# A change to a kernel

A Trainium2 kernel in raw Bass. Each change is traced through the code before it is run; then its result is given, and at the end why.

## The inputs

From the reference program:

~~~python
D_MODEL = 2048
BATCH = 1
SEQ = 256
DEPTH = 1
ATTN_HEAD_DIM = 128
ATTN_HEADS = D_MODEL // ATTN_HEAD_DIM
ATTN_WIDTH = ATTN_HEADS * ATTN_HEAD_DIM
MOBA_BLOCK = 256
MOBA_TOPK = 3
QUERY_CHUNK = 32
SSM_EXPAND = 2
SSM_INNER = SSM_EXPAND * D_MODEL
SSM_HEAD_DIM = 64
SSM_HEADS = SSM_INNER // SSM_HEAD_DIM
SSM_GROUPS = 8
SSM_STATE = 128
SSM_CONV = 4
SSM_CHUNK = 128
SSM_CONV_DIM = SSM_INNER + 2 * SSM_GROUPS * SSM_STATE
N_BRANCHES = 2
D_FF = 4 * D_MODEL
IN_SPLITS = (ATTN_WIDTH, ATTN_WIDTH, ATTN_WIDTH, SSM_INNER, SSM_CONV_DIM, SSM_HEADS, N_BRANCHES * D_MODEL)
IN_COLS = 3 * ATTN_WIDTH + SSM_INNER + SSM_CONV_DIM + SSM_HEADS + N_BRANCHES * D_MODEL
EPS = 1e-6
NEG_INF = -1e30
kernel_name = "hybrid_moba_ssd_gated_block"
_drawn_inputs = setup_inputs
def setup_inputs(seed: int = 0) -> dict:
    key = jax.random.key(seed)
    ks = jax.random.split(key, 18)
    f32 = jnp.float32
    def normal(k, shape, scale):
        return jax.random.normal(k, shape, f32) * scale
    x = normal(ks[0], (BATCH, SEQ, D_MODEL), 1.0)
    mix_norm_w = 1.0 + normal(ks[1], (DEPTH, D_MODEL), 0.02)
    w_in = normal(ks[2], (DEPTH, D_MODEL, IN_COLS), D_MODEL ** -0.5)
    q_norm_w = 1.0 + normal(ks[3], (DEPTH, ATTN_HEAD_DIM), 0.02)
    k_norm_w = 1.0 + normal(ks[4], (DEPTH, ATTN_HEAD_DIM), 0.02)
    conv_w = normal(ks[5], (DEPTH, SSM_CONV, SSM_CONV_DIM), SSM_CONV ** -0.5)
    conv_b = normal(ks[6], (DEPTH, SSM_CONV_DIM), 0.01)
    dt0 = jnp.exp(jax.random.uniform(ks[7], (DEPTH, SSM_HEADS), f32, math.log(1e-3), math.log(1e-1)))
    dt_bias = dt0 + jnp.log(-jnp.expm1(-dt0))
    a_log = jnp.log(jax.random.uniform(ks[8], (DEPTH, SSM_HEADS), f32, 1.0, 16.0))
    d_skip = 1.0 + normal(ks[9], (DEPTH, SSM_HEADS), 0.02)
    ssm_norm_w = 1.0 + normal(ks[10], (DEPTH, SSM_INNER), 0.02)
    w_attn_out = normal(ks[11], (DEPTH, ATTN_WIDTH, D_MODEL), ATTN_WIDTH ** -0.5)
    w_ssm_out = normal(ks[12], (DEPTH, SSM_INNER, D_MODEL), SSM_INNER ** -0.5)
    w_out = normal(ks[13], (DEPTH, D_MODEL, D_MODEL), D_MODEL ** -0.5)
    mlp_norm_w = 1.0 + normal(ks[14], (DEPTH, D_MODEL), 0.02)
    w_up = normal(ks[15], (DEPTH, D_MODEL, D_FF), D_MODEL ** -0.5)
    w_down = normal(ks[16], (DEPTH, D_FF, D_MODEL), D_FF ** -0.5)
    return {"x": x, "mix_norm_w": mix_norm_w, "w_in": w_in, "q_norm_w": q_norm_w, "k_norm_w": k_norm_w,
            "conv_w": conv_w, "conv_b": conv_b, "dt_bias": dt_bias, "a_log": a_log, "d_skip": d_skip,
            "ssm_norm_w": ssm_norm_w, "w_attn_out": w_attn_out, "w_ssm_out": w_ssm_out, "w_out": w_out,
            "mlp_norm_w": mlp_norm_w, "w_up": w_up, "w_down": w_down}
def setup_inputs(seed=0):
    import zlib
    import numpy as np
    out = dict(_drawn_inputs(seed))
    spreads = {}
    factors = {'mix_norm_w': 3.267,
     'q_norm_w': 8.0,
     'k_norm_w': 8.0,
     'conv_b': 7.886,
     'd_skip': 200.0,
     'ssm_norm_w': 16.128,
     'mlp_norm_w': 10.126}
    for name, (base, spread) in spreads.items():
        noise = np.random.default_rng([zlib.crc32(name.encode()), seed]).standard_normal(out[name].shape)
        drawn = base * np.exp(spread * noise) if base else spread * noise
        out[name] = __import__('jax').numpy.asarray(drawn.astype(out[name].dtype))
    for name, factor in factors.items():
        out[name] = (out[name] * factor).astype(out[name].dtype)
    return out
~~~

## The kernel

This version passes the check below. Parts that the changes do not touch are left out, as marked.

~~~python
import concourse.bass as bass
from concourse import mybir
from contextlib import ExitStack
D = 2048
T = 256
P = 128
NTOK = T // P
HD = 128
NH = D // HD
INNER = 2 * D
SHD = 64
SNH = INNER // SHD
# ... lines 13 to 22 left out
COLS = 512
KT = D // P
UK = 2
US = KT // UK
SLOTS = 4
LEAD = 3
XLEAD = 2
B_QKV = 0
# ... lines 31 to 36 left out
def build(nc, x, mix_norm_w, w_in, q_norm_w, k_norm_w, conv_w, conv_b, dt_bias, a_log, d_skip, ssm_norm_w,
# ... lines 38 to 47 left out
    with ctx:
        BASE = 16512
        KB = 1024
        at = {"RAW": 0, "HI": 16 * KB, "LO": 32 * KB, "A": 48 * KB, "B": 80 * KB, "C": 112 * KB, "D": 144 * KB,
              "E": 164 * KB, "W": 180 * KB}
        def sb(name, region, off, shape, dt=f32):
            return nc.alloc_sbuf_tensor_at(name, shape, dt, offset=BASE + at[region] + off)
        raw = [sb(f"raw{s}", "RAW", 4096 * s, [P, UK, COLS]) for s in range(SLOTS)]
        whi = [sb(f"whi{s}", "HI", 4096 * s, [P, UK, COLS], f32r) for s in range(SLOTS)]
        wlo = [sb(f"wlo{s}", "LO", 4096 * s, [P, UK, COLS], f32r) for s in range(SLOTS)]
        xT_hi = sb("xT_hi", "A", 0, [P, KT, T], f32r)
        xT_lo = sb("xT_lo", "A", 16 * KB, [P, KT, T], f32r)
        gT_hi = sb("gT_hi", "A", 0, [P, KT, T], f32r)
        gT_lo = sb("gT_lo", "A", 16 * KB, [P, KT, T], f32r)
        aT_hi = sb("aT_hi", "B", 0, [P, KT, T], f32r)
        aT_lo = sb("aT_lo", "B", 16 * KB, [P, KT, T], f32r)
        sT_lo = sb("sT_lo", "B", 0, [P, 2 * KT, T], f32r)
        hT_hi = sb("hT_hi", "B", 0, [P, KT, T], f32r)
        hT_lo = sb("hT_lo", "B", 16 * KB, [P, KT, T], f32r)
        q_st = sb("q_st", "C", 0, [P, NTOK, COLS])
        k_st = sb("k_st", "C", 4 * KB, [P, NTOK, COLS])
        v_st = sb("v_st", "C", 8 * KB, [P, NTOK, COLS])
        sq = sb("sq", "C", 12 * KB, [P, 8, HD])
        qT = sb("qT", "C", 16 * KB, [P, 4, T])
        kT = sb("kT", "C", 20 * KB, [P, 4, T])
        prob = sb("prob", "C", 24 * KB, [P, 3 * P])
        probT = sb("probT", "C", 24 * KB + 1536, [P, 3 * P])
        dist = sb("dist", "C", 24 * KB + 3072, [P, 3 * P])
        dist_i = sb("dist_i", "C", 24 * KB + 4608, [P, 3 * P], i32)
# ... lines 77 to 79 left out
        fT_lo = sb("fT_lo", "C", 16 * KB, [P, KT, T], f32r)
        dtw = sb("dtw", "D", 0, [P, KT, SNH])
        dtw_hl = sb("dtw_hl", "D", 4 * KB, [P, KT, 2 * SNH], f32r)
        prow = sb("prow", "D", 12 * KB, [P, 4, P])
        BT = sb("BT", "D", 0, [P, GROUPS, T])
        CT = sb("CT", "D", 8 * KB, [P, GROUPS, T])
        sgate = sb("sgate", "D", 0, [P, NTOK, D])
        x_in = sb("x_in", "E", 0, [P, NTOK, D])
        c_st = [sb(f"c_st{i}", "E", 4 * KB * i, [P, NTOK, COLS]) for i in range(2)]
        cacc = sb("cacc", "E", 8 * KB, [P, 4, T])
        cT = sb("cT", "E", 12 * KB, [P, 4, T])
        merged = sb("merged", "E", 0, [P, NTOK, D])
        h = sb("h", "E", 0, [P, NTOK, D])
        arow = sb("arow", "W", 8 * KB, [P, HG, P])
        M = sb("M", "W", 0, [P, HG, P])
        zs = sb("zs", "W", 4 * KB, [P, NTOK, COLS])
        xf = sb("xf", "W", 12 * KB, [P, HG, SHD])
        xd = sb("xd", "W", 14 * KB, [P, HG, SHD])
        yoff = sb("yoff", "W", 16 * KB, [P, HG, SHD])
        BTg = sb("BTg", "W", 18 * KB, [P, T])
        CTg = sb("CTg", "W", 19 * KB, [P, T])
        cb01 = sb("cb01", "W", 20 * KB, [P, P])
        cbm = sb("cbm", "W", 20 * KB + 512, [P, P])
# ... lines 103 to 108 stand in the diff
        woff = [21 * KB]
        def small(name, shape, dt=f32):
            n = 4
            for s in shape[1:]:
                n *= s
            t = sb(name, "W", woff[0], shape, dt)
            woff[0] += -(-n // 32) * 32
            return t
        ident = small("ident", [P, P])
        tri = small("tri", [P, P])
        strict = small("strict", [P, P])
        tri_mid = sb("tri_mid", "W", 13 * KB, [P, P])
# ... lines 121 to 137 left out
        acumT = sb("acumT", "W", 12 * KB, [P, T])
# ... lines 139 to 146 left out
        hss = small("hss", [P, NTOK, 4])
        hs2 = small("hs2", [P, 2])
        rstd2 = small("rstd2", [P, 2])
        assert BASE + at["W"] + woff[0] <= 229344, (woff[0], 229344 - BASE - at["W"])
# ... lines 151 to 156 stand in the diff
            return ctx.enter_context(nc.semaphore(name))
        raw_in = [sem(f"raw_in{s}") for s in range(SLOTS)]
        half_in = sem("half_in")
        half_hi = sem("half_hi")
        half_lo = sem("half_lo")
        hi_ready = sem("hi_ready")
        lo_ready = sem("lo_ready")
        unit_used = sem("unit_used")
        set_free = [sem(f"set_free{k}") for k in range(3)]
        x_loaded = [sem(f"x_loaded{c}") for c in range(5)]
# ... lines 167 to 172 stand in the diff
        mix_T = sem("mix_T")
        mix_ready = sem("mix_ready")
        par_T = sem("par_T")
        par_ready = sem("par_ready")
        x_T = sem("x_T")
        xT_hi_done = sem("xT_hi_done")
        xT_lo_done = sem("xT_lo_done")
# ... lines 180 to 280 left out
        def _(sp):
            def load_block(b, w, row0, col0):
                for s in range(SLOTS if isinstance(b, int) and b == 0 else 0, US):
                    sp.wait_ge(lo_ready, US * b + s - SLOTS + 1)
# ... lines 285 to 288 left out
            for kk in range(UK):
                sp.dma_start(raw[0][:, kk, :], w_in[kk * P:(kk + 1) * P, Q0:Q0 + COLS]) \
                    .then_inc((half_in, raw_in[0])[kk], 16)
# ... lines 292 to 298 left out
            load_block(B_QKV, w_in, 0, Q0)
            load_block(B_QKV + 1, w_in, 0, K0)
            load_block(B_QKV + 2, w_in, 0, V0)
# ... lines 302 to 305 left out
            with sp.Fori(1, 4) as g:
                load_block(B_QKV + 3 * g, w_in, 0, Q0 + g * COLS)
                load_block(B_QKV + 3 * g + 1, w_in, 0, K0 + g * COLS)
                load_block(B_QKV + 3 * g + 2, w_in, 0, V0 + g * COLS)
# ... lines 310 to 355 left out
        def _(pe):
            mm = nc.tensor.matmul
            def transpose(dst, src):
                return nc.tensor.transpose(dst, src, ident[:, :])
            def first_unit(hi, lo):
# ... lines 361 to 374 stand in the diff
                    pe.wait_ge(set_free[k], uses)
                for s in range(from_unit, US):
                    if ready:
                        ready(s)
                    pe.wait_ge(hi_ready, US * b + s + 1)
                    pe.wait_ge(lo_ready, US * b + s + 1)
                    sl = s % SLOTS
                    for t in range(NTOK):
                        for kk in range(UK):
                            kt = kt0 + s * UK + kk
                            dst = SETS[k][t][:, :]
                            xh = hi[:, kt, t * P:(t + 1) * P]
                            xl = lo[:, kt, t * P:(t + 1) * P]
                            mm(dst, xh, whi[sl][:, kk, :], start=(s == 0 and kk == 0), stop=False)
                            mm(dst, xh, wlo[sl][:, kk, :], start=False, stop=False)
                            last = mm(dst, xl, whi[sl][:, kk, :], start=False, stop=(s == US - 1 and kk == UK - 1))
                        if first and t == 0 and s == US - 1:
                            last.then_inc(first, 1)
                    last.then_inc(unit_used, 1)
                    for f in (after or {}).get(s, ()):
# ... lines 395 to 421 stand in the diff
                    if later(n):
                        pe.wait_ge(probT_ready, n)
                    transpose(ps[7][:, P:2 * P], prob[:, 0:P])
                    transpose(ps[7][:, 2 * P:3 * P], prob[:, P:2 * P])
                    transpose(ps[7][:, 0:P], prob[:, 2 * P:3 * P]).then_inc(p_T, 1)
                return f
            def at_pv(n, hh, g):
                def f():
# ... lines 430 to 433 left out
                    mm(ps[6][:, 0:T], v_st[:, 0, hh * HD:(hh + 1) * HD], probT[:, 0:T], start=True, stop=False)
                    mm(ps[6][:, P:T], v_st[:, 1, hh * HD:(hh + 1) * HD], probT[:, T:T + P], start=False,
# ... lines 436 to 448 left out
            def at_scores(n, hh):
                def f():
                    if later(n):
                        pe.wait_ge(aT_lo_done, n)
                    mm(ps[6][:, 0:T], qT[:, hh, P:T], kT[:, hh, :], start=True, stop=True)
                    mm(ps[6][:, T:T + P], qT[:, hh, 0:P], kT[:, hh, 0:P], start=True, stop=True).then_inc(scores, 1)
                return f
            def qk_transposes(g):
                def f():
                    for i, (st, (ba, bb)) in enumerate(((q_st, SETS[0]), (k_st, SETS[1]))):
                        pe.wait_ge(qk_normed, 2 * g + i + 1)
                        pe.wait_ge(set_free[i], g + 1)
                        for hh in range(4):
                            for t in range(NTOK):
                                o = (hh % 2) * T + t * P
                                last = transpose((ba, bb)[hh // 2][:, o:o + P], st[:, t, hh * HD:(hh + 1) * HD])
                        last.then_inc(qk_T, 1)
                return f
            def par_transposes():
                pe.wait_ge(par_loaded, 16 * 7)
                pe.wait_ge(xT_lo_done, 6)
                nc.tensor.transpose(ps[4][:, 0:CW_C - MLP_C], prow[0:CW_C - MLP_C, 0, :],
                                    ident[0:CW_C - MLP_C, 0:CW_C - MLP_C])
                for i in range(2):
                    last = nc.tensor.transpose(ps[4][:, 128 * (i + 1):128 * (i + 1) + 96], prow[0:96, 1 + i, :],
                                               ident[0:96, 0:96])
                last.then_inc(par_T, 1)
            def dt_matmuls():
                pe.wait_ge(dtw_hi_done, 1)
                pe.wait_ge(dtw_lo_done, 1)
                mm(ps[6][:, 0:T], dtw_hl[:, 0, :], xT_hi[:, 0, :], start=True, stop=False)
                for kt in range(KT):
                    mm(ps[6][0:SNH, 0:T], dtw_hl[:, kt, 0:SNH], xT_lo[:, kt, :], start=False, stop=False)
                for kt in range(1, KT):
                    last = mm(ps[6][:, 0:T], dtw_hl[:, kt, :], xT_hi[:, kt, :], start=False, stop=(kt == KT - 1))
                last.then_inc(dt_mm, 1)
            def dt_transposes():
                pe.wait_ge(dtT_ready, 1)
                for t in range(NTOK):
                    last = transpose(ps[7][:, t * P:(t + 1) * P], dtT[:, t * P:(t + 1) * P])
                last.then_inc(dt_back, 1)
            def decay_matmuls():
                pe.wait_ge(dt_ready, 1)
                pe.wait_ge(mid_ready, 1)
                mm(ps[6][:, 0:SNH], strict[:, :], la[:, 0, :], start=True, stop=True)
                mm(ps[6][:, SNH:2 * SNH], tri[:, :], la[:, 1, :], start=True, stop=True)
                for c in range(NTOK):
                    mm(ps[6][:, (c + 2) * SNH:(c + 3) * SNH], tri_mid[:, :], la[:, c, :], start=True, stop=True)
                for c in range(NTOK):
                    last = mm(ps[6][0:SNH, T + c * P:T + (c + 1) * P], la[:, c, :], tri_mid[:, :], start=True,
                              stop=True)
                last.then_inc(dec_mm, 1)
            pe.wait_ge(mix_ready, 1)
            first_unit(xT_hi, xT_lo)
            x_transposes(XLEAD)()
            a = {s: [x_transposes(XLEAD + s)] for s in range(1, US - XLEAD)}
            a[6] = [par_transposes]
            stream(B_QKV, 0, 0, xT_hi, xT_lo, ready=lambda s: pe.wait_ge(xT_lo_done, 2 * s + 2), after=a, from_unit=1)
            stream(B_QKV + 1, 1, 0, xT_hi, xT_lo, after={0: [dt_matmuls], 1: [dt_transposes]})
            pe.wait_ge(par_ready, 1)
            stream(B_QKV + 2, 2, 0, xT_hi, xT_lo, after={1: [decay_matmuls], 4: [qk_transposes(0)]})
            pe.wait_ge(dec_exp, 1)
            def qkv_group(g):
# ... lines 512 to 514 left out
                stream(B_QKV + 3 * g, 0, g, xT_hi, xT_lo, after=a[0])
# ... lines 516 to 521 left out
            def conv_T(m, i, staged, backs):
                def f():
# ... lines 524 to 530 left out
                    for c in range(4):
                        for t in range(NTOK):
                            o = (c % 2) * T + t * P
                            last = transpose(ps[4 + c // 2][:, o:o + P], c_st[i][:, t, c * P:(c + 1) * P])
                    last.then_inc(c_T, 1)
                return f
            def conv_back(m, src):
                def f():
                    pe.wait_ge(c_silu, m + 1)
                    for t in range(NTOK):
                        for c in range(4):
                            last = transpose(ps[4 + t][:, c * P:(c + 1) * P], src[:, c, t * P:(t + 1) * P])
                    last.then_inc(c_back, 1)
# ... lines 544 to 563 left out
                def f():
                    pe.wait_ge(xf_ready, n)
                    pe.wait_ge(cb01_ready, g + 1)
                    if later(g):
                        pe.wait_ge(yo_done, g)
                    mm(ps[7][:, :], cb01[:, :], xd[:, :, :].rearrange("p h d -> p (h d)"), start=True,
                       stop=True).then_inc(off_mm, 1)
                return f
            def ssd_y(n, c, g):
                def f():
# ... lines 574 to 577 left out
                    for hh in range(HG):
                        last = mm(ps[6][:, hh * SHD:(hh + 1) * SHD], M[:, hh, :], xf[:, hh, :], start=True,
                                  stop=True)
                    last.then_inc(y_mm, 1)
# ... lines 582 to 605 left out
            def y_transposes(G, i):
                def f():
                    pe.wait_ge(y_copied, G + 1)
                    for c in range(4):
                        for t in range(NTOK):
                            o = (c % 2) * T + t * P
                            last = transpose(ps[4 + 2 * i + c // 2][:, o:o + P], y_st[i][:, t, c * P:(c + 1) * P])
                    last.then_inc(y_T, 1)
                return f
            with pe.Fori(0, 2) as i:
                for k in range(2):
                    jb = 2 * i + k
                    G = 2 * jb
                    stream(B_GATE + jb, k, 18 + i, xT_hi, xT_lo,
                           after={2: [y_transposes(G, 0)], 6: [y_transposes(G + 1, 1)]})
            def m_transposes(j):
                def f():
# ... lines 623 to 625 left out
                    for c in range(4):
                        for t in range(NTOK):
                            o = (c % 2) * T + t * P
                            last = transpose(ps[4 + c // 2][:, o:o + P], m_st[:, t, c * P:(c + 1) * P])
                    last.then_inc(m_T, 1)
# ... lines 631 to 639 left out
            def h_transposes(j):
                def f():
# ... lines 642 to 647 left out
                    for c in range(4):
                        for t in range(NTOK):
                            o = (c % 2) * T + t * P
                            last = transpose(ps[ba + c // 2][:, o:o + P],
                                             h[:, t, j * COLS + c * P:j * COLS + (c + 1) * P])
                    last.then_inc(h_T, 1)
# ... lines 654 to 662 left out
            def r_transposes(q, u):
                def f():
# ... lines 665 to 669 left out
                    for c in range(4):
                        for t in range(NTOK):
                            o = (c % 2) * T + t * P
                            last = transpose(ps[ba + c // 2][:, o:o + P], r_st[:, t, c * P:(c + 1) * P])
                    last.then_inc(r_T, 1)
# ... lines 675 to 700 left out
        def _(act):
            A = nc.scalar.activation
            def split(b, s):
                if s >= US:
                    b, s = b + 1, s - US
                act.wait_ge(raw_in[s % SLOTS], 16 * ((US // SLOTS) * b + s // SLOTS + 1))
# ... lines 707 to 714 stand in the diff
                        f()
            def block_done(b):
                act.wait_ge(unit_used, US * b + US)
            for c in range(2):
# ... lines 719 to 721 left out
            act.wait_ge(const_ready, 1)
            act.wait_ge(const_ready, 1)
            A(gss[:, :], ident[:, 0:2], ACT.Copy)
            act.wait_ge(mix_T, 1)
# ... lines 726 to 741 stand in the diff
            for i in range(1, LEAD):
                split(0, i)
            def x_squares():
                for t in range(NTOK):
                    A(xjunk[t][:, :], x_in[:, t, :], ACT.Square, accum_out=xss[:, t:t + 1]).then_inc(xsq_done, 1)
            def dtw_round():
                act.wait_ge(dtw_loaded, 16)
                A(dtw_hl[:, :, 0:SNH], dtw[:, :, :], ACT.Copy).then_inc(dtw_hi_done, 1)
            def par_copy():
                act.wait_ge(par_T, 1)
                A(par[:, MLP_C:CW_C], ps[4][:, 0:CW_C - MLP_C], ACT.Copy)
                A(par[:, CW_C:CW_C + 96], ps[4][:, 128:224], ACT.Copy)
                A(par[:, CW_C + 96:NPAR], ps[4][:, 256:352], ACT.Copy).then_inc(par_ready, 1)
            def evac_qk(g, i, st):
                def f():
                    block_done(B_QKV + 3 * g + i)
# ... lines 758 to 761 left out
                    A(st[:, 0, :], SETS[i][0][:, :], ACT.Copy, scale=rstd1[:, 0:1])
                    A(st[:, 1, :], SETS[i][1][:, :], ACT.Copy, scale=rstd1[:, 1:2]).then_inc(set_free[i], 1)
                return f
            def evac_v(g):
                def f():
                    block_done(B_QKV + 3 * g + 2)
                    if later(g):
                        act.wait_ge(pv, 4 * g)
                    A(v_st[:, 0, :], SETS[2][0][:, :], ACT.Copy, scale=rstd1[:, 0:1])
                    A(v_st[:, 1, :], SETS[2][1][:, :], ACT.Copy, scale=rstd1[:, 1:2]).then_inc(set_free[2], 1)
                return f
            def evac_qkT(g):
                def f():
                    for i, (dst, w) in enumerate(((qT, QN_C), (kT, KN_C))):
# ... lines 776 to 779 left out
                        A(dst[:, 0:2, :], heads(SETS[i][0][:, :], 2), ACT.Copy, scale=par[:, w:w + 1])
                        A(dst[:, 2:4, :], heads(SETS[i][1][:, :], 2), ACT.Copy, scale=par[:, w:w + 1]) \
# ... lines 782 to 784 left out
                def f():
                    act.wait_ge(maxed, 2 * n + 2)
                    if later(n):
                        act.wait_ge(normed, 2 * n)
                    A(prob[:, 0:T], prob[:, 0:T], ACT.Exp, bias=negmax[:, 0:1], accum_out=psum_[:, 0:1])
                    A(prob[:, T:T + P], prob[:, T:T + P], ACT.Exp, bias=negmax[:, 1:2],
                      accum_out=psum_[:, 1:2]).then_inc(expd, 1)
                return f
            def at_copy(n):
                def f():
                    act.wait_ge(p_T, n + 1)
                    if later(n):
                        act.wait_ge(pv, n)
                    A(probT[:, :], ps[7][:, 0:3 * P], ACT.Copy).then_inc(probT_ready, 1)
                return f
            def at_hi(n):
                def f():
                    act.wait_ge(pv, n + 1)
                    A(aT_hi[:, bass.ds(n, 1), :].rearrange("p a t -> p (a t)"), ps[6][:, 0:T], ACT.Copy) \
                        .then_inc(aT_hi_done, 1)
# ... lines 805 to 814 left out
            def dt_chain():
                act.wait_ge(dt_back, 1)
                act.wait_ge(rstd1_ready, 1)
                for t in range(NTOK):
                    A(dts[0][:, t, :], ps[7][:, t * P:t * P + SNH], ACT.Copy, scale=rstd1[:, t:t + 1])
                    i = A(dts[6][:, t, :], ps[7][:, t * P + SNH:(t + 1) * P], ACT.Copy, scale=rstd1[:, t:t + 1])
# ... lines 821 to 827 left out
            def dtT_copy():
                act.wait_ge(dt_mm, 1)
                A(dtT[:, :], ps[6][:, 0:T], ACT.Copy).then_inc(dtT_ready, 1)
            def dec_chain():
                act.wait_ge(dec_mm, 1)
                A(acum[:, :, :].rearrange("p c h -> p (c h)"), ps[6][:, 2 * SNH:4 * SNH], ACT.Copy)
                A(acumT[0:SNH, :], ps[6][0:SNH, T:2 * T], ACT.Copy)
                A(dtd[:, :], ps[6][:, 0:SNH], ACT.Exp)
                A(eac[:, :], ps[6][:, SNH:2 * SNH], ACT.Exp).then_inc(dec_exp, 1)
# ... lines 837 to 847 stand in the diff
                a = attention(4 * g - 4)
                steps(B_QKV + 3 * g, add(a[0], 7, evac_qk(g, 0, q_st)))
                steps(B_QKV + 3 * g + 1, add(a[1], 7, evac_qk(g, 1, k_st)))
                a[2].setdefault(4, []).insert(0, evac_qkT(g))
                steps(B_QKV + 3 * g + 2, add(a[2], 7, evac_v(g)))
# ... lines 853 to 855 left out
            def conv_evac(m, k, i):
                def f():
                    block_done(B_CONV + m)
                    if not (isinstance(m, int) and m < 2):
                        act.wait_ge(c_T, m - 1)
                    A(c_st[i][:, 0, :], SETS[k][0][:, :], ACT.Copy, scale=rstd1[:, 0:1])
                    A(c_st[i][:, 1, :], SETS[k][1][:, :], ACT.Copy, scale=rstd1[:, 1:2]).then_inc(set_free[k], 1)
# ... lines 863 to 875 left out
            def conv_silu(m, dst):
                def f():
                    act.wait_ge(c_tap, 12 * m + 12)
                    A(dst, cacc[:, :, :], ACT.Silu).then_inc(c_silu, 1)
                return f
            def conv_out(m):
                def f():
                    g = m - 4
                    act.wait_ge(c_back, g + 1)
                    A(xs[:, bass.ds(g, 1), 0, :].rearrange("p a n -> p (a n)"), ps[4][:, :], ACT.Copy)
                    A(xs[:, bass.ds(g, 1), 1, :].rearrange("p a n -> p (a n)"), ps[5][:, :], ACT.Copy) \
                        .then_inc(c_out, 1)
                return f
            def conv_work(m, dst, kind, evac_f, more=None):
                d = dict(more or {})
                add(d, 1, conv_first(m))
                add(d, 4, conv_silu(m, dst))
# ... lines 893 to 908 left out
                def f():
                    act.wait_ge(seg_done, n + 1)
                    A(M[:, :, :], M[:, :, :], ACT.Exp).then_inc(dec_done, 1)
                return f
            def z_sigmoid(b, g):
                def f():
                    block_done(b)
                    if later(g):
                        act.wait_ge(yz_done, g)
                        act.wait_ge(ysq_done, 2 * g)
                    for t in range(NTOK):
                        A(zs[:, t, :], SETS[0][t][:, :], ACT.Sigmoid, scale=rstd1[:, t:t + 1]).then_inc(z_sig, 1)
                return f
            def agate(b, j):
                def f():
                    block_done(b)
                    for t in range(NTOK):
                        i = A(merged[:, t, bass.ds(j * COLS, COLS)], SETS[1][t][:, :], ACT.Sigmoid,
                              scale=rstd1[:, t:t + 1])
                    i.then_inc(set_free[1], 1)
                return f
            def y_squares(g):
                def f():
                    act.wait_ge(yz_done, g + 1)
                    if later(g):
                        act.wait_ge(yrs_done, g)
                    for t in range(NTOK):
                        A(zs[:, t, :], xs[:, bass.ds(g, 1), t, :].rearrange("p a n -> p (a n)"), ACT.Square,
                          accum_out=gss[:, t:t + 1]).then_inc(ysq_done, 1)
# ... lines 938 to 954 left out
                def f():
                    block_done(b)
                    for t in range(NTOK):
                        i = A(sgate[:, t, bass.ds(j * COLS, COLS)], SETS[k][t][:, :], ACT.Sigmoid,
                              scale=rstd1[:, t:t + 1])
                    i.then_inc(set_free[k], 1)
                return f
            def s_hi(G, i):
                def f():
                    act.wait_ge(y_T, G + 1)
                    for c in range(4):
                        A(sT_hi[:, bass.ds(4 * G + c, 1), :].rearrange("p a t -> p (a t)"),
                          ps[4 + 2 * i + c // 2][:, (c % 2) * T:(c % 2 + 1) * T], ACT.Copy,
                          scale=sw[i][:, c:c + 1]).then_inc(sT_hi_done, 1)
# ... lines 969 to 974 left out
            def half_evac(j):
                def f():
                    block_done(B_SSM + 2 * j)
                    if later(j):
                        act.wait_ge(m_step, 3 * j)
                    for t in range(NTOK):
                        i = A(s_half[:, t, :], SETS[0][t][:, :], ACT.Copy)
                    i.then_inc(set_free[0], 1)
                return f
            def g_hi(j):
                def f():
                    act.wait_ge(m_T, j + 1)
                    for i in range(2):
                        A(gT_hi[:, bass.ds(4 * j + 2 * i, 2), :], heads(ps[4 + i][:, :], 2), ACT.Copy) \
                            .then_inc(gT_hi_done, 1)
# ... lines 990 to 999 left out
                def f():
                    act.wait_ge(set_free[j % 2], 25 + j // 2)
                    act.wait_ge(h_sq, 2 * j)
                    for t in range(NTOK):
                        A(zs[:, t, :], h[:, t, j * COLS:(j + 1) * COLS], ACT.Square,
                          accum_out=hss[:, t, j:j + 1]).then_inc(h_sq, 1)
                return f
            def h_hi(j):
                def f():
                    act.wait_ge(h_T, j + 1)
                    ba = 6 if j % 2 == 0 else 4
                    for c in range(4):
                        kt = 4 * j + c
                        A(hT_hi[:, kt, :], ps[ba + c // 2][:, (c % 2) * T:(c % 2 + 1) * T], ACT.Copy,
                          scale=par[:, MLP_C + kt:MLP_C + kt + 1]).then_inc(hT_hi_done, 1)
# ... lines 1015 to 1018 left out
            def relu(b, k, n):
                def f():
# ... lines 1021 to 1025 left out
                    for t in range(NTOK):
                        i = A(r_st[:, t, :], SETS[k][t][:, :], ACT.Relu, scale=rstd2[:, t:t + 1])
                    i.then_inc(set_free[k], 1)
                return f
            def f_hi(n, u):
                def f():
                    act.wait_ge(r_T, n + 1)
                    for i in range(2):
                        A(fT_hi[:, 4 * u + 2 * i:4 * u + 2 * i + 2, :], heads(ps[4 + 2 * (u % 2) + i][:, :], 2),
                          ACT.Copy).then_inc(fT_hi_done, 1)
                return f
            def mlp(q, end=False):
# ... lines 1038 to 1046 left out
                for d in range(1, 4):
                    steps(b + 4 + d, last=end and d == 3)
# ... lines 1049 to 1055 left out
        def _(dve):
            V = nc.vector
            def split(b, s):
                if s >= US:
                    b, s = b + 1, s - US
# ... lines 1061 to 1087 stand in the diff
            for i in range(1, LEAD):
                split(0, i)
            def dtw_rest():
                dve.wait_ge(dtw_hi_done, 1)
                V.tensor_tensor(dtw_hl[:, :, SNH:2 * SNH], dtw[:, :, :], fp(dtw_hl[:, :, 0:SNH]), ALU.subtract) \
                    .then_inc(dtw_lo_done, 1)
            def x_mean():
# ... lines 1095 to 1147 left out
                def f():
                    n = 2 * g + i
                    dve.wait_ge(qk_rstd, n + 1)
                    v = st[:, :, :].rearrange("p t (h d) -> p (t h) d", d=HD)
                    V.tensor_tensor(v, v, over(rqk[:, :], 2, HD), ALU.mult).then_inc(qk_normed, 1)
# ... lines 1153 to 1172 left out
                def f():
                    dve.wait_ge(expd, n + 1)
                    V.reciprocal(pinv[:, :], psum_[:, :]).then_inc(inv_done, 1)
                    dve.wait_ge(inv_done, n + 1)
                    V.tensor_scalar(prob[:, 0:T], prob[:, 0:T], pinv[:, 0:1], None, ALU.mult).then_inc(normed, 1)
                    V.tensor_scalar(prob[:, T:T + P], prob[:, T:T + P], pinv[:, 1:2], None, ALU.mult) \
                        .then_inc(normed, 1)
                return f
            def at_lo(n):
                def f():
                    dve.wait_ge(aT_hi_done, n + 1)
                    V.tensor_tensor(aT_lo[:, bass.ds(n, 1), :].rearrange("p a t -> p (a t)"), ps[6][:, 0:T],
                                    fp(aT_hi[:, bass.ds(n, 1), :].rearrange("p a t -> p (a t)")),
                                    ALU.subtract).then_inc(aT_lo_done, 1)
# ... lines 1187 to 1193 left out
                    put(6 * hh, at_bias(n0 + hh, hh))
                    put(6 * hh + 1, at_norm(n0 + hh))
                    put(6 * hh + 4, at_lo(n0 + hh))
                return a
# ... lines 1198 to 1207 stand in the diff
                a = attention(4 * g - 4, g - 1)
                add(a[1], 1, qk_sums(g, 0))
                add(a[1], 3, qk_norm(g, 0, q_st))
                add(a[2], 1, qk_sums(g, 1))
                add(a[2], 3, qk_norm(g, 1, k_st))
                for i in range(3):
                    steps(B_QKV + 3 * g + i, a[i])
# ... lines 1215 to 1262 left out
                def f():
                    dve.wait_ge(cb_mm, n + 1)
                    V.tensor_tensor(cbm[:, :], ps[6][:, 0:P], tri[:, :], ALU.mult).then_inc(cbm_done, 1)
                    if c == 0:
                        if later(g):
                            dve.wait_ge(off_mm, g)
                        V.tensor_copy(cb01[:, :], ps[6][:, P:T]).then_inc(cb01_ready, 1)
                return f
            def ssd_M(n):
                def f():
                    dve.wait_ge(cbm_done, n + 1)
                    dve.wait_ge(dec_done, n + 1)
                    V.tensor_tensor(M[:, :, :], M[:, :, :], over(cbm[:, :], 1, HG), ALU.mult) \
                        .then_inc(M_ready, 1)
# ... lines 1277 to 1291 left out
            def z_gate(g):
                def f():
                    for t in range(NTOK):
                        dve.wait_ge(z_sig, 2 * g + 2)
                        i = V.scalar_tensor_tensor(zs[:, t, :], SETS[0][t][:, :], rstd1[:, t:t + 1], zs[:, t, :],
                                                   ALU.mult, ALU.mult)
                    i.then_inc(set_free[0], 1)
                return f
            def y_gated(g, k):
                def f():
                    dve.wait_ge(y_done, g + 1)
                    dve.wait_ge(set_free[0], 11 + g)
                    v = xs[:, bass.ds(g, 1), :, :].rearrange("p a t n -> p (a t) n")
                    V.tensor_tensor(v, v, zs[:, :, :], ALU.mult).then_inc(yz_done, 1)
# ... lines 1306 to 1318 left out
                def f():
                    block_done(b)
                    dve.wait_ge(set_free[1], 11 + 2 * j)
                    for t in range(NTOK):
                        v = merged[:, t, bass.ds(j * COLS, COLS)]
                        i = V.tensor_tensor(v, v, SETS[1][t][:, :], ALU.mult)
                    i.then_inc(set_free[1], 1)
# ... lines 1326 to 1374 left out
                def f():
                    for i in range(2):
                        dve.wait_ge(gT_hi_done, 2 * j + i + 1)
                        V.tensor_tensor(gT_lo[:, bass.ds(4 * j + 2 * i, 2), :], heads(ps[4 + i][:, :], 2),
                                        fp(gT_hi[:, bass.ds(4 * j + 2 * i, 2), :]), ALU.subtract) \
                            .then_inc(gT_lo_done, 1)
# ... lines 1381 to 1387 left out
                def f():
                    block_done(B_OUT + j)
                    dve.wait_ge(x_again, 16)
                    for t in range(NTOK):
                        v = h[:, t, j * COLS:(j + 1) * COLS]
                        i = V.tensor_tensor(v, v, SETS[j % 2][t][:, :], ALU.add)
                    i.then_inc(set_free[j % 2], 1)
                return f
            def h_lo(j):
                def f():
                    ba = 6 if j % 2 == 0 else 4
                    for half in range(2):
                        dve.wait_ge(hT_hi_done, 4 * j + 2 * half + 2)
                        for cc in range(2):
                            kt = 4 * j + 2 * half + cc
                            V.scalar_tensor_tensor(hT_lo[:, kt, :], ps[ba + half][:, cc * T:(cc + 1) * T],
                                                   par[:, MLP_C + kt:MLP_C + kt + 1], fp(hT_hi[:, kt, :]),
# ... lines 1405 to 1423 left out
            def h_down(q, d, last=False):
                def f():
                    if last:
                        dve.wait_ge(t0_used, 4)
                        v = h[:, 0, d * COLS:(d + 1) * COLS]
                        V.tensor_tensor(v, v, SETS[d % 2][0][:, :], ALU.add).then_inc(last_tile0, 1)
                        block_done(B_MLP + 8 * q + 4 + d)
                        v = h[:, 1, d * COLS:d * COLS + T]
                        V.tensor_tensor(v, v, SETS[d % 2][1][:, 0:T], ALU.add).then_inc(last_tile1, 1)
                        v = h[:, 1, d * COLS + T:(d + 1) * COLS]
                        V.tensor_tensor(v, v, SETS[d % 2][1][:, T:2 * T], ALU.add).then_inc(set_free[d % 2], 1)
                        return
                    block_done(B_MLP + 8 * q + 4 + d)
                    for t in range(NTOK):
                        v = h[:, t, d * COLS:(d + 1) * COLS]
                        i = V.tensor_tensor(v, v, SETS[d % 2][t][:, :], ALU.add)
                    i.then_inc(set_free[d % 2], 1)
                return f
            def mlp(q, end=False):
# ... lines 1443 to 1449 left out
                for d in range(1, 4):
                    steps(b + 4 + d, {7: [h_down(q, d, end and d == 3)]}, last=end and d == 3)
# ... lines 1452 to 1456 left out
        def _(pool):
            G = nc.gpsimd
            G.memset(ident[:, :], 0.0).then_inc(const_step, 1)
# ... lines 1460 to 1462 left out
            G.affine_select(out=ident[:, :], in_=ident[:, :], compare_op=ALU.not_equal, fill=1.0, base=0,
# ... lines 1464 to 1482 left out
            def load_params():
# ... lines 1484 to 1489 left out
                for i in range(2):
                    pool.dma_start(prow[0:96, 1 + i, :],
                                  conv_w[0, 2 * i:2 * i + 2, :].rearrange("k (a b) -> (k a) b", b=P)) \
# ... lines 1493 to 1499 stand in the diff
            pool.wait_ge(par_ready, 1)
            G.tensor_scalar(par[:, QN_C:QN_C + 1], par[:, QN_C:QN_C + 1], HD ** -0.5, None, ALU.mult) \
                .then_inc(const_ready, 1)
# ... lines 1503 to 1514 left out
            qk_work(0, 0, q_st)
            qk_work(0, 1, k_st)
            with pool.Fori(1, 4) as g:
                qk_work(g, 0, q_st)
# ... lines 1519 to 1604 left out
~~~

## The check

Each version is built for the chip and then run in the instruction-level simulator with its race detector on. The run must end, and the outputs must be finite and agree with the reference within bounds. A version can fail by a data race, a semaphore race, a deadlock, NaN or inf, wrong values, a read of memory that it has not written, or a refusal by the build. The simulator fills memory that was never written with NaN and refuses most reads of bytes that still belong to an earlier tile.

## Change 1, to the kernel above

~~~diff
--- before.py
+++ after.py
@@ -103,6 +103,7 @@
         dtT = sb("dtT", "W", 0, [P, T])
         la = sb("la", "W", 1 * KB, [P, NTOK, SNH])
         y_st = [sb(f"y_st{i}", "W", 4 * KB * i, [P, NTOK, GW]) for i in range(2)]
+        blank = sb("blank", "W", 4 * KB, [P, P])
         s_half = sb("s_half", "W", 0, [P, NTOK, COLS])
         m_st = sb("m_st", "W", 8 * KB, [P, NTOK, COLS])
         r_st = sb("r_st", "W", 0, [P, NTOK, COLS])
@@ -151,6 +152,8 @@
         dts = [sb(f"dts{i}", "C", 12 * KB + 512 * i, [P, NTOK, SNH]) for i in range(8)]
         xjunk = [sb(f"xjunk{t}", "B", 8 * KB * t, [P, D]) for t in range(NTOK)]
         X_BANK = [6, 7, 4, 5, 2, 3, 6, 7]
+        def x_bank(i, kk):
+            return 3 if (i, kk) == (0, 1) else X_BANK[i]
         ps = [ctx.enter_context(nc.psum_tensor(f"ps{i}", [P, 512], f32)) for i in range(8)]
         SETS = [(ps[0], ps[1]), (ps[2], ps[3]), (ps[4], ps[5])]
         def sem(name):
@@ -167,6 +170,7 @@
         par_loaded = sem("par_loaded")
         row_loaded = sem("row_loaded")
         dtw_loaded = sem("dtw_loaded")
+        blank_ready = sem("blank_ready")
         const_step = sem("const_step")
         const_ready = sem("const_ready")
         mix_loaded = sem("mix_loaded")
@@ -361,14 +365,13 @@
                 for kk in range(UK):
                     pe.wait_ge(xT_lo_done, kk + 1)
                     pe.wait_ge((half_hi, hi_ready)[kk], 1)
+                    for t in range(NTOK):
+                        mm(SETS[0][t][:, :], hi[:, kk, t * P:(t + 1) * P], whi[0][:, kk, :], start=(kk == 0), stop=False)
+                        mm(SETS[0][t][:, :], lo[:, kk, t * P:(t + 1) * P], whi[0][:, kk, :], start=False, stop=False)
                     pe.wait_ge((half_lo, lo_ready)[kk], 1)
                     for t in range(NTOK):
-                        dst = SETS[0][t][:, :]
-                        xh = hi[:, kk, t * P:(t + 1) * P]
-                        xl = lo[:, kk, t * P:(t + 1) * P]
-                        mm(dst, xh, whi[0][:, kk, :], start=(kk == 0), stop=False)
-                        mm(dst, xl, whi[0][:, kk, :], start=False, stop=False)
-                        last = mm(dst, xh, wlo[0][:, kk, :], start=False, stop=False)
+                        last = mm(SETS[0][t][:, :], hi[:, kk, t * P:(t + 1) * P], wlo[0][:, kk, :], start=False,
+                                  stop=False)
                 last.then_inc(unit_used, 1)
             def stream(b, k, uses, hi, lo, kt0=0, ready=None, after=None, first=None, from_unit=0):
                 if later(uses):
@@ -395,27 +398,27 @@
                         f()
             def keep_clock(n):
                 for _ in range(n):
-                    transpose(ps[1][:, 0:P], ident[:, :])
+                    mm(ps[1][:, 0:P], blank[:, :], blank[:, :], start=True, stop=True)
+            pe.wait_ge(blank_ready, 1)
+            keep_clock(4)
             pe.wait_ge(const_ready, 1)
-            keep_clock(8)
             pe.wait_ge(mix_loaded, 16)
             nc.tensor.transpose(ps[0][:, 0:KT], prow[0:KT, 3, :], ident[0:KT, 0:KT]).then_inc(mix_T, 1)
             def x_transposes(i):
                 def f():
                     pe.wait_ge(x_loaded[i if i < 2 else i // 2 + 1], 16)
-                    if i >= 6:
-                        pe.wait_ge(xT_lo_done, 2 * (i - 5))
+                    if i >= 5:
+                        pe.wait_ge(xT_lo_done, 2 * max(i - 5, 1))
                     for kk in range(2):
                         for t in range(NTOK):
                             kt = 2 * i + kk
-                            last = transpose(ps[X_BANK[i]][:, kk * T + t * P:kk * T + (t + 1) * P],
+                            last = transpose(ps[x_bank(i, kk)][:, kk * T + t * P:kk * T + (t + 1) * P],
                                              x_in[:, t, kt * P:(kt + 1) * P])
                     last.then_inc(x_T, 1)
                 return f
             x_transposes(0)()
-            keep_clock(6)
+            keep_clock(2)
             x_transposes(1)()
-            keep_clock(4)
             def at_transpose(n):
                 def f():
                     pe.wait_ge(normed, 2 * n + 2)
@@ -707,8 +710,10 @@
                 if not (isinstance(b, int) and b == 0 and s < SLOTS):
                     act.wait_ge(unit_used, US * b + s - SLOTS + 1)
                 A(whi[s % SLOTS][:, :, :], raw[s % SLOTS][:, :, :], ACT.Copy).then_inc(hi_ready, 1)
-            def steps(b, work=None, last=False):
+            def steps(b, work=None, last=False, early=None):
                 for s in range(US):
+                    for f in (early or {}).get(s, ()):
+                        f()
                     if not (last and s + LEAD >= US):
                         split(b, s + LEAD)
                     for f in (work or {}).get(s, ()):
@@ -726,16 +731,17 @@
             A(par[:, 0:KT], ps[0][:, 0:KT], ACT.Copy).then_inc(mix_ready, 1)
             act.wait_ge(mix_ready, 1)
             def x_hi(i):
-                def f():
+                def f(kks=(0, 1)):
                     act.wait_ge(x_T, i + 1)
-                    for kk in range(2):
+                    for kk in kks:
                         kt = 2 * i + kk
-                        A(xT_hi[:, kt, :], ps[X_BANK[i]][:, kk * T:(kk + 1) * T], ACT.Copy,
+                        A(xT_hi[:, kt, :], ps[x_bank(i, kk)][:, kk * T:(kk + 1) * T], ACT.Copy,
                           scale=par[:, MIX_C + kt:MIX_C + kt + 1]).then_inc(xT_hi_done, 1)
                 return f
-            x_hi(0)()
+            x_hi(0)((0,))
             act.wait_ge(half_in, 16)
             A(whi[0][:, 0, :], raw[0][:, 0, :], ACT.Copy).then_inc(half_hi, 1)
+            x_hi(0)((1,))
             act.wait_ge(raw_in[0], 16)
             A(whi[0][:, 1, :], raw[0][:, 1, :], ACT.Copy).then_inc(hi_ready, 1)
             x_hi(1)()
@@ -837,11 +843,8 @@
             def add(d, step, f):
                 d.setdefault(step, []).append(f)
                 return d
-            w = {s: [x_hi(XLEAD + s)] for s in range(US - XLEAD)}
-            w[5] = w[5] + [dtw_round]
-            w[6] = [x_squares]
-            w[7] = [par_copy, evac_qk(0, 0, q_st)]
-            steps(B_QKV, w)
+            w = {5: [dtw_round], 6: [x_squares], 7: [par_copy, evac_qk(0, 0, q_st)]}
+            steps(B_QKV, w, early={s: [x_hi(XLEAD + s)] for s in range(US - XLEAD)})
             steps(B_QKV + 1, {1: [dtT_copy], 2: [dt_chain], 7: [evac_qk(0, 1, k_st)]})
             steps(B_QKV + 2, {1: [dec_chain], 4: [evac_qkT(0)], 7: [evac_v(0)]})
             def qkv_group(g):
@@ -1061,27 +1064,31 @@
                 dve.wait_ge(hi_ready, US * b + s + 1)
                 V.tensor_tensor(wlo[s % SLOTS][:, :, :], raw[s % SLOTS][:, :, :], fp(whi[s % SLOTS][:, :, :]),
                                 ALU.subtract).then_inc(lo_ready, 1)
-            def steps(b, work=None, last=False):
+            def steps(b, work=None, last=False, early=None):
                 for s in range(US):
+                    for f in (early or {}).get(s, ()):
+                        f()
                     if not (last and s + LEAD >= US):
                         split(b, s + LEAD)
                     for f in (work or {}).get(s, ()):
                         f()
             def block_done(b):
                 dve.wait_ge(unit_used, US * b + US)
+            V.memset(blank[:, :], 0.0).then_inc(blank_ready, 1)
             dve.wait_ge(mix_ready, 1)
             def x_lo(i):
-                def f():
-                    dve.wait_ge(xT_hi_done, 2 * i + 2)
-                    for kk in range(2):
+                def f(kks=(0, 1)):
+                    for kk in kks:
                         kt = 2 * i + kk
-                        V.scalar_tensor_tensor(xT_lo[:, kt, :], ps[X_BANK[i]][:, kk * T:(kk + 1) * T],
+                        dve.wait_ge(xT_hi_done, 2 * i + 2 if i else kk + 1)
+                        V.scalar_tensor_tensor(xT_lo[:, kt, :], ps[x_bank(i, kk)][:, kk * T:(kk + 1) * T],
                                                par[:, MIX_C + kt:MIX_C + kt + 1], fp(xT_hi[:, kt, :]), ALU.mult,
                                                ALU.subtract).then_inc(xT_lo_done, 1)
                 return f
-            x_lo(0)()
+            x_lo(0)((0,))
             dve.wait_ge(half_hi, 1)
             V.tensor_tensor(wlo[0][:, 0, :], raw[0][:, 0, :], fp(whi[0][:, 0, :]), ALU.subtract).then_inc(half_lo, 1)
+            x_lo(0)((1,))
             dve.wait_ge(hi_ready, 1)
             V.tensor_tensor(wlo[0][:, 1, :], raw[0][:, 1, :], fp(whi[0][:, 1, :]), ALU.subtract).then_inc(lo_ready, 1)
             x_lo(1)()
@@ -1198,10 +1205,7 @@
             def add(d, step, f):
                 d.setdefault(step, []).append(f)
                 return d
-            w = {s: [x_lo(XLEAD + s)] for s in range(US - XLEAD)}
-            w[5] = w[5] + [dtw_rest]
-            w[6] = [x_mean]
-            steps(B_QKV, w)
+            steps(B_QKV, {5: [dtw_rest], 6: [x_mean]}, early={s: [x_lo(XLEAD + s)] for s in range(US - XLEAD)})
             steps(B_QKV + 1, {2: [dt_chain], 4: [qk_sums(0, 0)], 5: [qk_norm(0, 0, q_st)]})
             steps(B_QKV + 2, {1: [qk_sums(0, 1)], 2: [dec_chain], 3: [qk_norm(0, 1, k_st)]})
             def qkv_group(g):
@@ -1493,7 +1497,7 @@
                         .then_inc(par_loaded, 16)
                 for w, dst in ((dt_bias, dbias), (a_log, alog), (d_skip, dskip)):
                     pool.dma_start(dst[:, :], w[0].partition_broadcast(P)).then_inc(row_loaded, 16)
-            pool.wait_ge(x_T, 2)
+            pool.wait_ge(x_T, 5)
             load_params()
             pool.wait_ge(xms_done, 1)
             G.tensor_tensor(rstd1[:, :], xss[:, :], neghalf[:, 0:2], ALU.pow).then_inc(rstd1_ready, 1)
~~~

### Trace

1. The hunks in order.
 - `blank` [P, P] fp32 at W+4 KB (512 bytes), over `zs`, `y_st[1]`, M's neighbourhood.
 - `x_bank(0, 1)` becomes bank 3; all others stay `X_BANK`.
 - New semaphore `blank_ready`.
 - `first_unit`: the hi products of both tiles are issued before the wait for `half_lo`/`lo_ready`.
 - `keep_clock`: now a matmul of `blank` into ps[1][:, 0:128]; counts 4, 2, 0 in place of 8, 6, 4.
 - `x_transposes`: the wait on `xT_lo_done` starts at i = 5.
 - ACT and DVE `steps` gain `early`; `x_hi(0)`/`x_lo(0)` split by kk.
 - DVE memset of `blank`; Pool waits `x_T >= 5` before `load_params`.

2. `blank` bytes: W+4096 to W+4608 in each partition. Early neighbours in W: `dtT` at 0..1 KB, `la` at 1 KB..2 KB, `M` at 0..4 KB (HG is 512/64 = 8, so 4096 bytes, ending exactly at 4 KB), `zs` 4..8 KB, `tri_mid` 13 KB, `acumT` 12 KB. Does any other tile reach 4 KB early? `zs` is first written by `z_sigmoid`, blocks later. The last `blank` read is `keep_clock(2)` before `x_transposes(1)`. ACT reaches `zs` after `block_done(b)` on `unit_used`, raised by later PE matmuls, which complete in program order. The names in omitted lines 77 to 79 and 121 to 137 are not visible. `small` starts at 21 KB, clear of it.

3. Is `blank` written before the read? `V.memset(blank[:, :], 0.0).then_inc(blank_ready, 1)` stands before DVE's `wait_ge(mix_ready, 1)`; PE waits `blank_ready >= 1`. No printed DVE wait precedes it, so no cycle appears. The operands are fp32 on both sides with fp32 PSUM output, the same kind as the `cb01`/`xd` matmul: legal. N = 128 is inside a bank.

4. ps[1] columns 0:128: `keep_clock(4)`, then `keep_clock(2)`, then `first_unit` with `start=True` for t = 1. All are TensorE writes in program order, and no other engine reads ps[1] before `evac_qk`. `x_transposes` never names bank 1. `mix_T` goes to ps[0], ACT reads it and raises `mix_ready`; PE waits `mix_ready` before `first_unit`. That wait is kept.

5. `first_unit` reordering. For kk = 0: wait `xT_lo_done >= 1`, `half_hi >= 1`, then t = 0 hi with start, lo×whi; t = 1 the same; then wait `half_lo`, wlo products. For kk = 1: `xT_lo_done >= 2`, `hi_ready >= 1`; `start=False`. The start occurs once per bank, so the bits clear once. Does `xT_lo_done >= 1` prove `xT_hi` kt 0? DVE read it after `xT_hi_done >= 1`, so yes. Transitive visibility holds. `last` still carries `unit_used`, and earlier matmuls complete before it.

6. Bank choice for x. i = 0: kk 0 goes to bank 6 columns 0:256; kk 1 to bank 3 columns 256:512. i = 1 uses bank 7, i = 2 bank 4, i = 3 bank 5, i = 4 bank 2, i = 5 bank 3, i = 6 bank 6, i = 7 bank 7. The bank 3 reuse at i = 5 needs kt 1 read by ACT and DVE. The new wait gives `2 * max(0, 1)` = 2: `xT_lo_done >= 2`. DVE increments in order: kt 0 gives 1, kt 1 gives 2. DVE's kt 1 read follows `xT_hi_done >= 2`, so ACT's read finished too. i = 6 waits 2: covers bank 6. i = 7 waits 4: covers bank 7 with kt 2, 3. Closed.

7. Collision between ACT's kk 0 read on bank 6 and DVE? `x_lo(0)((0,))` waits `xT_hi_done >= 1`, so ACT's kt 0 read has ended; ACT's next read is bank 3, which explains the split. DVE reads bank 6 while ACT may read bank 3: different banks. For kk 1 DVE waits 2, then reads bank 3 while ACT goes on to bank 7. Was PE writing bank 3 then? `x_transposes(5)` is held by count 2. `x_T` is one count after all four transposes, so PE is off both banks before ACT reads.

8. For i = 1: DVE waits `2*1+2` = 4 before kk 0 and again kk 1; same value. The expression `2 * i + 2 if i else kk + 1` parses as (2i+2) if i else kk+1. While DVE reads bank 7 at i = 1, ACT reads bank 4 for i = 2. Different. i = 4 to 5: banks 2, 3. Closed.

9. ACT `early` ordering. Step s: `x_hi(2+s)`, then `split(0, s+3)`. `split(0, 4)` at s = 1 waits `unit_used >= 1`. PE order: `first_unit`, `x_transposes(2)`, then `stream` from s = 1 whose `ready` waits `xT_lo_done >= 2s+2`, with transposes for 2+s after unit s. At ACT s = 0: `x_hi(2)` needs `x_T >= 3`: PE issues it after `first_unit`, needing `xT_lo_done >= 2` and `lo_ready >= 1`, both raised before `steps`. At s = 1: `x_hi(3)` needs `x_T >= 4`, after PE unit 1, which needs `xT_lo_done >= 4` (`x_lo(1)`) and `hi_ready`/`lo_ready >= 2`, from `split(0, 1)` before `steps`. At s = 2: `x_hi(4)` needs PE unit 2: `xT_lo_done >= 6` from `x_lo(2)` at DVE s = 0 and `lo_ready >= 3`, from `split(0, 2)`. At s = 3: `x_hi(5)` needs unit 3: `xT_lo_done >= 8` (`x_lo(3)` at DVE s = 1), ready 4 from `split(0, 3)` at s = 0. At s = 5: `x_hi(7)` after unit 5, needing ready 6, from `split(0, 5)` at s = 2, and 12, from `x_lo(5)` at s = 3. Unit 7 needs ready 8 from `split(0, 7)` at s = 4 and 16 from `x_lo(7)` at s = 5. No cycle. `split(0, 8)` becomes `split(1, 0)` at s = 5, needing `unit_used >= 5`, already true.

10. Loads: the initial loads of raw slots 1 to 3 are left out (lines 292 to 298), unchanged. Slot reuse on SP waits `lo_ready >= s-3`; DVE's early x work does not alter that. The PE's own slot protection is `unit_used`; DVE's overwriting of `wlo` is covered through `hi_ready`, since ACT waited `unit_used` first.

11. Does `par_transposes` survive? It runs after unit 6 and writes ps[4] with wait `xT_lo_done >= 6`: i = 2 read. Pool now waits `x_T >= 5` before the params; `x_T` 5 comes from `x_transposes(4)`, after unit 2 and independent of the params. `par_loaded` is needed only after unit 6. But does Pool owe anything to those first five? Its const work precedes the wait, and `mix_loaded` stands apart. `xms_done` follows. No cycle.

12. xjunk: `x_squares` writes region B at step 6, and `dtw_round` remains at work step 5, after `x_hi(7)`. DVE `dtw_rest` waits `dtw_hi_done`; `x_mean` presumably waits `xsq_done`. `SETS[1]` = banks 2, 3 is first used by block 1, PE-ordered after transposes 4, 5; is the ACT/DVE read of bank 3 done? The unit 7 `ready` wait of 16 proves all reads done. Banks 6, 7 for `dt_matmuls` and `dt_transposes` likewise, and the x reads of `SETS[2]` at block 2.

13. Same-engine hazards: ACT's `x_hi(0)` and `whi[0]` copies write disjoint ranges. DVE reads `raw[0]` kk 0 under `half_hi`, and ACT had waited `half_in`. ACT previously read `par` after `mix_ready`; that wait stays. DVE's blank memset has no same-engine consumer. The `whi[0]` kk 0 copy is used by PE at `half_hi`, and the hi-product order is guarded. PE's removed `const_ready` before the first `keep_clock` is fine because `ident` is not read until after it.

14. Forecast: every moved access has an ordering. The riskiest is the second use of bank 3 at i = 5, closed by `pe.wait_ge(xT_lo_done, 2 * max(i - 5, 1))`; next is `blank` beside unprinted tiles in W. The expected result is a pass.

Verdict before the run: it passes the check (chance of passing: 88 in 100).

### Result

The version passed the check. It also gave the right result on a Trainium2 chip.

## Why change 1 passed

A near version failed with a data race:

~~~text
PsumBankConflict: PSUM bank conflict (core 0): DVE READ(ps6) and the earlier Activation READ(ps6) both use PSUM bank 6, partitions 0-31, and nothing orders them: the earlier instruction is Activation instruction #7 and engine DVE is only synchronized with Activation instructions through #5.
Prior Instruction I-8843 : ACT Activation wait:S[x_T]>=1 out=[dt.float32r@xT_hi_61_set+256:[[4096, 128], [1, 256]]] in=[dt.float32@ps6_set+256:[[512, 128], [1, 256]], 0, dt.float32@par_119_set+1:[[306, 128], [1, 1]], 0] func=ActivationFunctionType.Copy  update:S[xT_hi_done]++1
[cut]
~~~

From that version to this one:

~~~diff
--- before.py
+++ after.py
@@ -153,4 +153,6 @@
         xjunk = [sb(f"xjunk{t}", "B", 8 * KB * t, [P, D]) for t in range(NTOK)]
         X_BANK = [6, 7, 4, 5, 2, 3, 6, 7]
+        def x_bank(i, kk):
+            return 3 if (i, kk) == (0, 1) else X_BANK[i]
         ps = [ctx.enter_context(nc.psum_tensor(f"ps{i}", [P, 512], f32)) for i in range(8)]
         SETS = [(ps[0], ps[1]), (ps[2], ps[3]), (ps[4], ps[5])]
@@ -406,10 +408,10 @@
                 def f():
                     pe.wait_ge(x_loaded[i if i < 2 else i // 2 + 1], 16)
-                    if i >= 6:
-                        pe.wait_ge(xT_lo_done, 2 * (i - 5))
+                    if i >= 5:
+                        pe.wait_ge(xT_lo_done, 2 * max(i - 5, 1))
                     for kk in range(2):
                         for t in range(NTOK):
                             kt = 2 * i + kk
-                            last = transpose(ps[X_BANK[i]][:, kk * T + t * P:kk * T + (t + 1) * P],
+                            last = transpose(ps[x_bank(i, kk)][:, kk * T + t * P:kk * T + (t + 1) * P],
                                              x_in[:, t, kt * P:(kt + 1) * P])
                     last.then_inc(x_T, 1)
@@ -734,5 +736,5 @@
                     for kk in kks:
                         kt = 2 * i + kk
-                        A(xT_hi[:, kt, :], ps[X_BANK[i]][:, kk * T:(kk + 1) * T], ACT.Copy,
+                        A(xT_hi[:, kt, :], ps[x_bank(i, kk)][:, kk * T:(kk + 1) * T], ACT.Copy,
                           scale=par[:, MIX_C + kt:MIX_C + kt + 1]).then_inc(xT_hi_done, 1)
                 return f
@@ -1079,6 +1081,6 @@
                     for kk in kks:
                         kt = 2 * i + kk
-                        dve.wait_ge(xT_hi_done, kt + 1)
-                        V.scalar_tensor_tensor(xT_lo[:, kt, :], ps[X_BANK[i]][:, kk * T:(kk + 1) * T],
+                        dve.wait_ge(xT_hi_done, 2 * i + 2 if i else kk + 1)
+                        V.scalar_tensor_tensor(xT_lo[:, kt, :], ps[x_bank(i, kk)][:, kk * T:(kk + 1) * T],
                                                par[:, MIX_C + kt:MIX_C + kt + 1], fp(xT_hi[:, kt, :]), ALU.mult,
                                                ALU.subtract).then_inc(xT_lo_done, 1)
~~~

The easiest place to break is the halved `x_hi(0)` and `x_lo(0)`. DVE now starts on kt 0 once `xT_hi_done` reaches 1, while ACT may be reading kt 1. `x_bank` returns 3 for `(0, 1)`, so ACT reads bank 3 while DVE reads bank 6.

The near version used `ps[X_BANK[i]]` for both halves. Its message names an Activation read of `ps6_set+256`, output `xT_hi_61_set+256`, which is kt 1, against a DVE read of bank 6. DVE was synchronized only through Activation #5, not #7. The DVE instruction is not printed; it is likely the kt 0 read behind `dve.wait_ge(xT_hi_done, kt + 1)`.

The rule comes from the Trainium skill's PSUM page and the message: two engines may not access one bank and quadrant unordered, even for two reads.

For later i both halves share a bank, so the wait `2 * i + 2 if i else kk + 1` holds DVE until ACT has read both. At i = 1 it waits for 4. The near version's `kt + 1` waited for 3 before kt 2, leaving ACT's kt 3 read of bank 7 unordered (read from the code; the message does not report this pair).

Bank 3 is written again at i = 5. `2 * max(i - 5, 1)` gives 2, so both engines have finished kt 1. The passing kernel before the change waited for `2 * i + 2` before either half.

The trace in hindsight. The forecast was right. Step 7 decided it: it saw that ACT's kt 1 read is in bank 3 while DVE reads bank 6. Steps 6 and 8 closed the bank 3 reuse and the later pairs.

Step 2 is false in "`la` at 1 KB..2 KB": `[P, NTOK, SNH]` is 2 × 64 × 4 = 512 bytes, so `la` ends at 1.5 KB. `blank` is still clear of it.

Step 2 rested on left-out tiles in W, step 10 on left-out initial loads, and step 12 on "presumably" for `x_mean`. The result settles the doubt about early overlap with `blank` for this version, and the chip run gave the right result.

To carry over. When a producer's signal is split so that a second engine starts on the first half, check whether the first engine still reads the same PSUM bank and quadrant for the other half, and recount the reuse wait of any bank that is newly used.
